# A change to a kernel

A Trainium2 kernel in Tile. Each change is traced through the code before it is run; then its result is given, and at the end why.

## The inputs

From the reference program:

~~~python
D_MODEL = 1024
BATCH = 1
SEQ = 1024
DEPTH = 2
DEC_BATCH = 1
DEC_SEQ = 32
PAST_LEN = 256
CHUNK = 64
N_A = DEPTH // 2
N_B = DEPTH - N_A
POOL_WINDOWS = (2, 4, 8, 16)
POOL_GROUP = D_MODEL // 8
POOL_WIDTH = 4 * POOL_GROUP
POOL_HIST = max(POOL_WINDOWS) - 1
N_DIFF_HEADS = 4
DIFF_HEAD_DIM = D_MODEL // 16
DIFF_V_DIM = 2 * DIFF_HEAD_DIM
DIFF_Q_WIDTH = N_DIFF_HEADS * 2 * DIFF_HEAD_DIM
DIFF_OUT_WIDTH = N_DIFF_HEADS * DIFF_V_DIM
N_MEM = 256
N_MEM_HEADS = 4
MEM_HEAD_DIM = D_MODEL // 8
MEM_WIDTH = N_MEM_HEADS * MEM_HEAD_DIM
MIX_IN = POOL_WIDTH + MEM_WIDTH
MIX_OUT = POOL_WIDTH + MEM_WIDTH
D_FF = 4 * D_MODEL
Q_BLOCK = 128
EPS = 1e-6
kernel_name = "yoco_pool_diffattn_streaming_step"
_drawn_inputs = setup_inputs
def setup_inputs(seed: int = 0) -> dict:
    key = jax.random.key(seed)
    ks = iter(jax.random.split(key, 32))
    f32 = jnp.float32
    nrm = lambda shape, s=1.0: jax.random.normal(next(ks), shape, f32) * s
    gain = lambda shape: 1.0 + 0.05 * jax.random.normal(next(ks), shape, f32)
    return {
        "x_prompt": nrm((BATCH, SEQ, D_MODEL)),
        "x_sample": nrm((DEC_BATCH, DEC_SEQ, D_MODEL)),
        "mem_prompt": nrm((BATCH, N_MEM, D_MODEL)),
        "cache_k": nrm((DEC_BATCH, PAST_LEN, N_DIFF_HEADS, DIFF_V_DIM)),
        "cache_v": nrm((DEC_BATCH, PAST_LEN, N_DIFF_HEADS, DIFF_V_DIM)),
        "cache_mem_k": nrm((DEPTH, DEC_BATCH, N_MEM, N_MEM_HEADS, MEM_HEAD_DIM)),
        "cache_mem_v": nrm((DEPTH, DEC_BATCH, N_MEM, N_MEM_HEADS, MEM_HEAD_DIM)),
        "state_pool": nrm((N_A, DEC_BATCH, POOL_HIST, POOL_WIDTH)),
        "g_attn": gain((DEPTH, D_MODEL)),
        "w_in": nrm((DEPTH, D_MODEL, MIX_IN), D_MODEL ** -0.5),
        "w_out": nrm((DEPTH, MIX_OUT, D_MODEL), MIX_OUT ** -0.5),
        "g_mem": gain((DEPTH, D_MODEL)),
        "w_mem_kv": nrm((DEPTH, D_MODEL, 2 * MEM_WIDTH), D_MODEL ** -0.5),
        "g_ffn": gain((DEPTH, D_MODEL)),
        "w_ff1": nrm((DEPTH, D_MODEL, D_FF), D_MODEL ** -0.5),
        "w_ff2": nrm((DEPTH, D_FF, D_MODEL), D_FF ** -0.5),
        "w_pool": nrm((N_A, 4, POOL_GROUP, POOL_GROUP), POOL_GROUP ** -0.5),
        "pool_scale": gain((N_A, POOL_WIDTH)),
        "lambda_qk": nrm((N_B, 4, DIFF_HEAD_DIM), 0.1),
        "g_subln": gain((N_B, DIFF_V_DIM)),
        "g_kv": gain((D_MODEL,)),
        "w_kv": nrm((D_MODEL, 2 * N_DIFF_HEADS * DIFF_V_DIM), D_MODEL ** -0.5),
        "g_final": gain((D_MODEL,)),
    }
def setup_inputs(seed=0):
    import zlib
    import numpy as np
    out = dict(_drawn_inputs(seed))
    spreads = {}
    factors = {'g_subln': 4.257}
    for name, (base, spread) in spreads.items():
        noise = np.random.default_rng([zlib.crc32(name.encode()), seed]).standard_normal(out[name].shape)
        drawn = base * np.exp(spread * noise) if base else spread * noise
        out[name] = __import__('jax').numpy.asarray(drawn.astype(out[name].dtype))
    for name, factor in factors.items():
        out[name] = (out[name] * factor).astype(out[name].dtype)
    return out
~~~

## The kernel

This version passes the check below. Parts that the changes do not touch are left out, as marked.

~~~python
import math
from contextlib import ExitStack
import numpy as np
import concourse.bass as bass
import concourse.tile as tile
from concourse import mybir
F32 = mybir.dt.float32
F32R = mybir.dt.float32r
AF = mybir.ActivationFunctionType
ALU = mybir.AluOpType
AX = mybir.AxisListType
D = 1024
SEQ = 1024
NS = 32
NT = SEQ + NS
GW = 352
NG = 3
C = 8
PAST = 256
EPS = 1e-6
LAM_INIT = 0.8 - 0.6 * math.exp(-0.3)
SLOPES = [2.0 ** (-2 * (h + 1)) for h in range(4)]
SC_MEM = 128.0 ** -0.5
SC_DIFF = 64.0 ** -0.5
NB = 16
NW = 8
NRAW = 6
NWB = 14
STEPS = 44
LAG = 22
ORDER = (2, 0, 1)
YOFF = 896
GA, GM, GF, GKV, GFIN, PSC, GSUB = 0, 16, 32, 48, 56, 64, 68
class Kern:
    def __init__(self, ctx, tc, t):
        self.ctx, self.tc, self.nc, self.t = ctx, tc, tc.nc, t
    def mm3(self, ps, ah, al, bh, bl, first, last, more=False):
        mm = self.nc.tensor.matmul
        mm(ps, lhsT=ah, rhs=bh, start=first, stop=False, skip_group_check=more)
        mm(ps, lhsT=ah, rhs=bl, start=False, stop=False, skip_group_check=more)
        mm(ps, lhsT=al, rhs=bh, start=False, stop=last, skip_group_check=more)
    def split(self, hi, lo, src, lo_eng=None):
        self.nc.scalar.copy(hi, src)
        (lo_eng or self.nc.vector).tensor_tensor(lo, src, hi.bitcast(F32), ALU.subtract)
# ... lines 45 to 69 left out
    def raw_tile(self, src):
        raw = self.wpool.tile([128, 4, 128], F32, tag="wraw", name="wraw", bufs=NRAW)
        self.nc.sync.dma_start(raw.rearrange("p a b -> p (a b)"), src)
        return raw
    def weight_load(self):
        if self.wstop:
            return
        w = next(self.wlist, None)
        if w is None:
            self.wstop = True
        else:
            self.wraw.append(([self.raw_tile(w[0][:, 512 * a:512 * a + 512]) for a in range(2)],) + w[1:])
    def part(self, src, eng):
        pool, n = self.wdest
        hi = pool.tile([128, 4, 128], F32R, tag="whi", name="whi", bufs=n)
        lo = pool.tile([128, 4, 128], F32R, tag="wlo", name="wlo", bufs=n)
        self.nc.scalar.copy(hi, src)
        eng.tensor_tensor(lo, src, hi.bitcast(F32), ALU.subtract)
        return hi, lo
    def weight_split(self):
        nc = self.nc
        if not self.wraw:
            self.weight_load()
        if not self.wraw:
            return
        raws, gcol, eng = self.wraw.pop(0)
        if gcol is not None:
            for a, raw in enumerate(raws):
                g = self.gains[:, gcol + 4 * a:gcol + 4 * a + 4].unsqueeze(2).broadcast_to([128, 4, 128])
                nc.gpsimd.tensor_tensor(raw, raw, g, ALU.mult)
        self.wready.append([self.part(raw, eng) for raw in raws])
    def weight(self):
        while len(self.wready) < 1 + self.ahead:
            n = len(self.wready)
            self.weight_split()
            if len(self.wready) == n:
                break
        return self.wready.pop(0)
    def dense(self, ps, W, g):
        for _ in self.g_dense(ps, W, g):
            pass
    def g_dense(self, ps, W, g, chunks=range(C)):
        for c in chunks:
            hi, lo = W[c // 4]
            self.mm3(ps, hi[:, c % 4, :], lo[:, c % 4, :], self.xh[g][:, c, :], self.xl[g][:, c, :],
                     c == 0, c == C - 1)
            yield 0.45
        if chunks[-1] == C - 1:
            self.tick()
    def stile(self):
        return self.xtile() if self.xbanks else self.sctile()[:, :512]
    def xtile(self):
        return self.psum.tile([128, 512], F32, tag="xb", name="xb", bufs=4)
    def banks(self, name, xbanks):
        self.xbanks = xbanks
        return self.tc.tile_pool(name=name, bufs=1, space=bass.MemoryType.PSUM, reuse_waits="tile")
    def mmtile(self):
        return self.psum.tile([128, 512], F32, tag="mm", name="mm", bufs=2)
    def dntile(self):
        return self.psum.tile([128, 512], F32, tag="dn", name="dn", bufs=2)
    def sctile(self):
        return self.psum.tile([128, 1024], F32, tag="sc", name="sc", bufs=2)
    def alloc_x(self, g):
        h = self.xpool.tile([128, C, GW], F32R, tag=f"xh{g}", name=f"xh{g}")
        l = self.xpool.tile([128, C, GW], F32R, tag=f"xl{g}", name=f"xl{g}")
        self.xh[g], self.xl[g] = h, l
    def after(self, tiles, fn):
        self.pend.append([tiles, fn])
    def tick(self):
        due = [x for x in self.pend if x[0] <= 1]
        self.pend = [[n - 1, fn] for n, fn in self.pend if n > 1]
        for _, fn in due:
            fn()
    def sumsq_add(self, acc, x, first, pool, N=GW, tag="sq", eng=None):
        nc = self.nc
        if first:
            nc.scalar.activation(acc, x, AF.Square)
            return
        sq = pool.tile([128, N], F32, tag=tag, name="sq", bufs=2)
        nc.scalar.activation(sq, x, AF.Square)
        (eng or nc.vector).tensor_tensor(acc, acc, sq, ALU.add)
    def rstd(self, acc, n, r, pool=None, tile=None, out=False):
        nc = self.nc
        N = r.shape[-1]
        ps = (tile or self.stile)()[:, :N]
# ... lines 155 to 157 left out
        y = (pool or self.base).tile([128, N], F32, tag="rs_y", name="rs_y", bufs=1)
        nc.scalar.activation(y, ps, AF.Ln, bias=self.epsc, scale=1.0 / n)
# ... lines 160 to 165 left out
    def new_rs(self, g):
        self.rs[g] = self.xpool.tile([128, GW], F32, tag=f"rs{g}", name=f"rs{g}")
        return self.rs[g]
    def take(self, x, g, c, gcol=None, pool=(1, 3, 5)):
        h, lo = self.xh[g][:, c, :], self.xl[g][:, c, :]
        if gcol is None:
            self.split(h, lo, x, self.nc.gpsimd if c in pool else self.nc.vector)
            return
        gain = self.gains[:, gcol + c:gcol + c + 1]
        self.nc.scalar.mul(h, x, gain)
        self.nc.vector.scalar_tensor_tensor(lo, x, gain, h.bitcast(F32), ALU.mult, ALU.subtract)
    def setup(self):
        nc, t, ctx, tc = self.nc, self.t, self.ctx, self.tc
        self.done = set()
        self.pu, self.pend, self.last_exp, self.last_add = {}, [], None, None
        self.wlist, self.wraw, self.wready, self.ahead, self.wstop = self.weights(), [], [], 1, False
        self.base = ctx.enter_context(tc.tile_pool(name="base", bufs=1))
        self.dram = ctx.enter_context(tc.tile_pool(name="dram", bufs=1, space=bass.MemoryType.DRAM))
        nc.scalar.preload_act_table_set("natural_log_exp_and_others")
        self.wpool = ctx.enter_context(tc.tile_pool(name="wpool", bufs=1))
        self.wdest = self.wpool, NW
        self.xpool = ctx.enter_context(tc.tile_pool(name="xpool", bufs=1))
        self.xh, self.xl, self.rs = [None] * NG, [None] * NG, [None] * NG
        b = self.base
        self.gains = b.tile([128, 69], F32, name="gains")
        nc.sync.dma_start(self.gains, t["gains"])
        self.ones = b.tile([128, 128], F32, name="ones")
        nc.vector.memset(self.ones, 1.0)
        self.epsc = b.tile([128, 1], F32, name="epsc")
        nc.vector.memset(self.epsc, EPS)
        self.kscr = [[self.dram.tile([128, 256], F32, name=f"kscr{l}{h}") for h in range(4)] for l in range(2)]
        self.vscr = [[self.dram.tile([128, 2, 128], F32, name=f"vscr{l}{h}") for h in range(4)] for l in range(2)]
        self.oscr = [[self.dram.tile([128, NT], F32, name=f"oscr{l}{c}") for c in range(8)] for l in range(2)]
        self.xscr = [self.dram.tile([128, C, GW], F32, name=f"xscr{g}") for g in range(NG)]
    def setup_late(self, b):
        nc, t = self.nc, self.t
        self.dtab = b.tile([128, 1152], F32R, name="dtab")
        self.slid = b.tile([128, 4, 128], F32R, name="slid")
        self.dists = b.tile([128, 288], F32, name="dists")
        self.claim(b, (("os", 512, 2),))
        nc.sync.dma_start(self.dists, t["dists"])
        for i in range(0, 1152, 384):
            dt = b.tile([128, 384], F32, tag="os", name="dt", bufs=2)
# ... lines 209 to 212 left out
        lq = b.tile([128, 388], F32, tag="os", name="lq", bufs=2)
# ... lines 214 to 221 left out
        self.lam = b.tile([128, 1], F32, name="lam")
        nc.vector.tensor_scalar(self.lam, ex[:, 0:1], ex[:, 1:2], LAM_INIT, ALU.subtract, ALU.add)
        self.gsub = b.tile([128, 1], F32, name="gsub")
        nc.vector.tensor_scalar(self.gsub, self.gains[:, GSUB:GSUB + 1], 1.0 - LAM_INIT, None, ALU.mult)
    def mem_load(self, p):
        self.mx = p.tile([128, C, 256], F32, name="memx", tag="memx")
        self.nc.sync.dma_start(self.mx, self.t["mem"])
    def mem_rstd(self, p):
        self.mr = p.tile([128, 256], F32, tag="mr", name="mr")
        acc = p.tile([128, 256], F32, tag="mks", name="macc", bufs=2)
        for c in range(C):
            self.sumsq_add(acc, self.mx[:, c, :], c == 0, p, 256, "mvs", self.nc.gpsimd)
        self.rstd(acc, D, self.mr)
    def mem_gain(self, l, p):
        for _ in self.mem_gains(l, p):
            pass
    def mem_gains(self, l, p):
        nc = self.nc
        self.mh = p.tile([128, C, 256], F32R, tag="mh", name="mh")
        self.ml = p.tile([128, C, 256], F32R, tag="ml", name="ml")
        for c in range(C):
            k = GM + 8 * l + c
            g = self.gains[:, k:k + 1]
            nc.scalar.mul(self.mh[:, c, :], self.mx[:, c, :], g)
            nc.vector.scalar_tensor_tensor(self.ml[:, c, :], self.mx[:, c, :], g, self.mh[:, c, :].bitcast(F32),
                                           ALU.mult, ALU.subtract)
            yield
    def mem_parts(self, p):
        yield from self.mem_gains(0, p)
        self.mem_rstd(p)
    def mem_kv(self, l, j, p):
        nc, t = self.nc, self.t
        W = self.weight()
        ps = self.dntile()[:, :256]
# ... lines 256 to 260 left out
        s = p.tile([128, 256], F32, tag="mks", name="mks", bufs=2)
# ... lines 262 to 267 left out
    def mem_v(self, l, j, s, p):
        nc, t = self.nc, self.t
        pt = self.dntile()[:, :256]
        for a in range(2):
            nc.tensor.transpose(pt[:, 128 * a:128 * a + 128], s[:, 128 * a:128 * a + 128], self.ident)
        s2 = p.tile([128, 2, 128], F32, tag="mvs", name="mvs", bufs=2)
        nc.scalar.copy(s2.rearrange("p a b -> p (a b)"), pt)
        nc.sync.dma_start(t["mem_v"][l, j - 4], s2)
        nc.sync.dma_start(self.vscr[l][j - 4], s2)
    def mem_project(self, l, h, p, out, qs, gate=()):
        nc = self.nc
        W = self.weight()
        for key in gate:
            yield from self.until(key)
        q = [self.qp.tile([128, 2, 512], F32R, tag="q", name="mq", bufs=self.nq) for a in range(2)]
        for g in range(NG):
            ps = self.dntile()[:, :GW]
            yield from self.g_dense(ps, W, g)
            qf = p.tile([128, GW], F32, tag="qf", name="qf", bufs=2)
            nc.vector.tensor_tensor(qf, ps, self.rs[g], ALU.mult)
# ... lines 288 to 295 left out
    def mem_load_kv(self, l, h, p):
        nc, t = self.nc, self.t
        kr = p.tile([128, 256], F32, tag="mkr", name="mkr", bufs=1)
        nc.sync.dma_start(kr, self.kscr[l][h])
        k = p.tile([128, 2, 256], F32R, tag="mk", name="mk", bufs=self.nmk)
        v = p.tile([128, 2, 2, 128], F32R, tag="mv", name="mv", bufs=self.nmk)
        self.split(k[:, 0], k[:, 1], kr)
        vr = p.tile([128, 2, 128], F32, tag="mkr", name="mvr", bufs=1)
        nc.sync.dma_start(vr, self.vscr[l][h])
        self.split(v[:, 0], v[:, 1], vr)
        return k, v
    def mem_scores(self, p, kv, q, key):
# ... lines 308 to 310 left out
        for i in range(4):
            qc = slice(128 * i, 128 * i + 128)
            self.mm3(sc[:, 256 * i:256 * i + 256], q[:, 0, qc], q[:, 1, qc], k[:, 0], k[:, 1], True, True)
            if i < 3:
                yield 0.33
# ... lines 316 to 322 left out
    def mem_values(self, l, h, half, p, kv, pr):
# ... lines 324 to 326 left out
        for a in range(2):
# ... lines 328 to 331 left out
            ph = p.tile([128, 512], F32R, tag="aTh", name="aTh", bufs=2)
            pl = p.tile([128, 512], F32R, tag="aTl", name="aTl", bufs=2)
            self.split(ph, pl, pt)
            parts.append((ph, pl))
            yield 0.6
        po = self.mmtile()
        for a in range(2):
            self.mm3(po, v[:, 0, a], v[:, 1, a], parts[a][0], parts[a][1], a == 0, a == 1)
            yield 0.65
        o = p.tile([128, 512], F32, tag="os", name="mo", bufs=2)
        nc.scalar.copy(o, po)
        nc.sync.dma_start(self.oscr[l][4 + h][:, 512 * half:512 * half + 512], o)
    def mem_sample(self, l, p, qs):
        nc, t = self.nc, self.t
        kc = self.qp.tile([128, 4, 256], F32, tag="q", name="mkc", bufs=self.nq)
        vc = self.qp.tile([128, 4, 2, 128], F32, tag="q", name="mvc", bufs=self.nq)
# ... lines 348 to 351 left out
        for h in range(4):
            nc.tensor.matmul(sc[NS * h:NS * h + NS, :256], lhsT=qs[:, h, :], rhs=kc[:, h, :], start=True, stop=True)
        pr, rs = self.softmax(p, sc, 128, 1, 256, SC_MEM)
        nc.gpsimd.tensor_scalar(pr, pr, rs[:, 0:1], 1.0, ALU.mult, ALU.mult)
# ... lines 356 to 359 left out
        aT = p.tile([128, 256], F32, tag="aTh", name="msT", bufs=2)
        nc.scalar.copy(aT, pt)
        yield from self.wait(2)
        po = self.mmtile()[:, :128]
        for h in range(4):
            for a in range(2):
                b = 128 * a + NS * h
                nc.tensor.matmul(po[:, NS * h:NS * h + NS], lhsT=vc[:, h, a, :], rhs=aT[:, b:b + NS],
                                 start=a == 0, stop=a == 1)
        o = p.tile([128, 4, NS], F32, tag="os", name="oss", bufs=2)
        nc.scalar.copy(o.rearrange("p a b -> p (a b)"), po)
        for h in range(4):
            nc.sync.dma_start(self.oscr[l][4 + h][:, SEQ:], o[:, h, :])
        yield 0.6
    def mem_unit(self, l, p, fill, qq, sample):
        for h in range(4):
            self.need(fill, qq, h)
            with self.tc.issue_after(self.last_exp.ins) if self.last_exp else ExitStack():
                kv = self.mem_load_kv(l, h, p)
            self.last_exp = None
            if h == 3:
                self.side.append(sample)
            for half in range(2):
                yield from self.backlog(2)
                yield from self.mem_scores(p, kv, qq[h][half], ("m", l, h, half))
                self.later(3, self.mem_values(l, h, half, p, kv, self.mem_pr))
    def until(self, key):
        while key not in self.done:
            yield None
    def wait(self, w):
        while w > 0:
            yield 1.0
            w -= 1.0
    def drive(self, units, fill, ratio):
        self.queue, self.side, self.round = [], [], 0
        for unit in units:
            while self.step(unit, fill, ratio):
                pass
        idle = iter(())
        while self.queue or self.side:
            self.step(idle, fill, ratio)
    def step(self, unit, fill, ratio):
        w = next(unit, None)
        alive = w is not None
        owed = w or 0.0
# ... lines 405 to 425 left out
    def weave(self, main, other):
        for i, w in enumerate(main):
            yield w
            if i % 2:
                next(other, None)
        for _ in other:
            pass
    def backlog(self, n):
        while len(self.queue) > n:
            yield 0.3
    def later(self, rounds, gen):
        self.queue.append((self.round + rounds, gen))
    def need(self, fill, where, k):
        while k not in where:
            t = next(fill, 0.0)
            assert t is not None or k in where
    def softmax(self, p, sc, P, n, W, scale, tag="pA3"):
        nc = self.nc
        st = p.tile([128, 16], F32, tag="st", name="st", bufs=4)
        pr = p.tile([128, n * W], F32, tag=tag, name="pr", bufs=2)
        nc.vector.tensor_reduce(st[:P, 0:n], sc[:P, :n * W].rearrange("p (a b) -> p a b", a=n), AX.X, ALU.max)
        nc.vector.tensor_scalar(st[:P, 4:4 + n], st[:P, 0:n], -scale, None, ALU.mult)
        for i in range(n):
            s = slice(W * i, W * i + W)
            nc.scalar.activation(pr[:P, s], sc[:P, s], AF.Exp, bias=st[:P, 4 + i:5 + i], scale=scale,
                                 accum_out=st[:P, 8 + i:9 + i])
        nc.vector.reciprocal(st[:P, 12:12 + n], st[:P, 8:8 + n])
        return pr, st[:, 12:16]
    def pool_tile(self, g):
        nc, t = self.nc, self.t
        U = self.qp.tile([128, 30 + SEQ + NS], F32, tag="q", name="U", bufs=self.nq)
        nc.gpsimd.memset(U[:, 0:15], 0.0)
        nc.sync.dma_start(U[:, 15 + SEQ:30 + SEQ], t["hist"][g])
        return U
    def pool_dense(self, W, U, gg, tile=None):
        nc = self.nc
        ps = (tile or self.dntile)()[:, :GW]
        yield from self.g_dense(ps, W, gg)
        n = min(GW, SEQ - gg * GW)
        nc.vector.tensor_tensor(U[:, 15 + gg * GW:15 + gg * GW + n], ps[:, :n], self.rs[gg][:, :n], ALU.mult)
        if n < GW:
            nc.vector.tensor_tensor(U[:, 30 + SEQ:], ps[:, n:], self.rs[gg][:, n:], ALU.mult)
    def pool_project(self, g, p):
        W = self.weight()
        U = self.pool_tile(g)
        for gg in range(NG):
            yield from self.pool_dense(W, U, gg)
        self.pu[g] = U
    def pool_diff(self, g, p, U, out):
        nc, t = self.nc, self.t
        w = 2 << g
        E = 30 + SEQ + NS
# ... lines 478 to 481 left out
        for k in range(g + 1):
            lo, sh = (2 << k) - 1, 1 << k
            dst = self.qp.tile([128, E], F32, tag="q", name="S", bufs=self.nq)
# ... lines 485 to 488 left out
        e = p.tile([128, 16], F32, tag="edge", name="edge", bufs=1)
# ... lines 490 to 496 left out
        dh = self.qp.tile([128, NT], F32R, tag="q", name="dh", bufs=self.nq)
        dl = self.qp.tile([128, NT], F32R, tag="q", name="dl", bufs=self.nq)
# ... lines 499 to 503 left out
    def pool_out(self, g, p, d):
        dh, dl = d
        nc = self.nc
        sc = self.gains[:, PSC + g:PSC + g + 1]
        for gg in range(NG):
            s = slice(gg * GW, (gg + 1) * GW)
            ps = self.mmtile()[:, :GW]
            self.mm3(ps, self.wph[:, g, :], self.wpl[:, g, :], dh[:, s], dl[:, s], True, True)
            o = p.tile([128, GW], F32, tag="os", name="po", bufs=2)
            nc.scalar.mul(o, ps, sc)
            nc.sync.dma_start(self.oscr[0][g][:, s], o)
            yield 0.45
    def mix0(self, U, mp):
        nc, t = self.nc, self.t
        with self.tc.tile_pool(name="att0", bufs=1, reuse_waits="tile") as p:
            qs = p.tile([128, 4, NS], F32, name="mqs")
            self.claim(p, (("qf", GW, 2), ("st", 16, 4), ("pA3", 1024, 2), ("aTh", 512, 2), ("aTl", 512, 2),
                           ("mkr", 256, 1), ("mk", 512, 1), ("mv", 512, 1), ("os", 512, 2)))
            self.icnt = p.tile([128, 16], F32, name="icnt")
            nc.sync.dma_start(self.icnt, t["icnt"])
            W = [self.weight() for _ in range(2)]
# ... lines 525 to 529 left out
            wr = p.tile([128, 4, 128], F32, tag="pA3", name="wpr", bufs=2)
            self.wph = mp.tile([128, 4, 128], F32R, tag="wph", name="wph")
            self.wpl = mp.tile([128, 4, 128], F32R, tag="wpl", name="wpl")
# ... lines 533 to 536 left out
    def claim(self, p, tags):
        for tag, n, bufs in tags:
            p.tile([128, n], F32, tag=tag, name=tag, bufs=bufs)
    def mix0_drive(self, p, mp, dd, qq, qs, U):
        fill = self.fill0(p, mp, dd, qq, qs, U)
        self.drive([self.mem_unit(0, p, fill, qq, self.mem_sample(0, p, qs))], fill, 1.9)
        for w in fill:
            assert w is not None
    def fill0(self, p, mp, dd, qq, qs, U):
        def kv(*js):
            for j in js:
                yield from self.mem_kv(0, j, mp)
# ... lines 549 to 567 left out
    def diff_project(self, h, p, out, smp):
        nc, t = self.nc, self.t
        W = self.weight()
        kst = self.pd.tile([128, NT], F32, tag="kst", name="kst", bufs=1)
        for g in ORDER if h == 0 else range(NG):
            ps = self.dntile()[:, :GW]
            yield from self.g_dense(ps, W, g)
            nc.vector.tensor_tensor(kst[:, g * GW:(g + 1) * GW], ps, self.rs[g], ALU.mult)
        nc.sync.dma_start(t["kT"][h], kst)
        W = self.weight()
        if h:
            yield from self.until(("v", h - 1))
        vst = self.pd.tile([128, NT], F32, tag="vst", name="vst", bufs=1)
        for g in range(NG):
            ps = self.dntile()[:, :GW]
            yield from self.g_dense(ps, W, g)
            nc.vector.tensor_tensor(vst[:, g * GW:(g + 1) * GW], ps, self.rs[g], ALU.mult)
        nc.sync.dma_start(t["vT"][h], vst)
        W = self.weight()
        Q = []
        for g in range(NG):
            ps = self.dntile()[:, :GW]
            yield from self.g_dense(ps, W, g)
            qf = p.tile([128, GW], F32, tag="qf", name="qf", bufs=2)
            nc.vector.tensor_tensor(qf, ps, self.rs[g], ALU.mult)
# ... lines 593 to 595 left out
            while lo < end:
# ... lines 597 to 599 left out
                if len(Q) == n:
                    Q.append(self.qp.tile([128, 2, 2, 256], F32R, tag="q", name="Q", bufs=self.nq))
# ... lines 602 to 614 left out
    def diff_keys(self, h, d, p, smp):
        nc = self.nc
        kst = d["kst"]
        KS = self.pd.tile([128, 2, SEQ], F32R, tag="ks", name="KS", bufs=1)
# ... lines 619 to 627 left out
    def diff_vals(self, h, d, p, smp):
        nc = self.nc
        vst = d["vst"]
        V = self.pd.tile([128, 2, 8, 128], F32R, tag="v", name="V", bufs=1)
# ... lines 632 to 645 left out
    def combine(self, p, P, W, p0, p1, r0, lr1):
        nc = self.nc
        nc.scalar.mul(p1[:P, :W], p1[:P, :W], lr1)
        nc.vector.scalar_tensor_tensor(p0[:P, :W], p0[:P, :W], r0, p1[:P, :W], ALU.mult, ALU.subtract)
    def diff_scores(self, h, pair, p, d, A):
# ... lines 651 to 653 left out
        KS = d["KS"]
        for i in (2 * pair, 2 * pair + 1):
            qc = slice((i % 2) * 128, (i % 2) * 128 + 128)
            Wi = max(256, 128 * (i + 1))
            st = self.pd.tile([128, 8], F32, tag="std", name="std", bufs=4)
            prs = []
            for c in range(2):
# ... lines 661 to 664 left out
                for k in range(0, Wi, n):
                    y = k - 128 * i + YOFF
                    o = sc[:, k:k + n]
                    nc.tensor.matmul(o, lhsT=self.slid[:, h, :], rhs=self.dtab[:, y:y + n], start=True, stop=False)
                    nc.tensor.matmul(o, lhsT=q[:, c, 0, qc], rhs=KS[:, c, k:k + n], start=False, stop=False)
                    nc.tensor.matmul(o, lhsT=q[:, c, 1, qc], rhs=KS[:, c, k:k + n], start=False, stop=True)
                nc.vector.tensor_reduce(st[:, c:c + 1], sc, AX.X, ALU.max)
                nc.vector.tensor_scalar(st[:, 2 + c:3 + c], st[:, c:c + 1], -SC_DIFF, None, ALU.mult)
                if c:
                    pr = p.tile([128, Wk], F32, tag="p1", name="pr", bufs=1)
                else:
                    pr = (p if pair % 2 else self.pd).tile([128, Wk], F32, tag=f"pA{2 + pair % 2}", name="pr", bufs=2)
# ... lines 677 to 690 left out
    def diff_values(self, h, pair, p, d, A):
        nc = self.nc
        V = d["V"]
        nk = 2 * (pair + 1)
        po = None
        for kk in range(0, nk + 2, 2):
            if kk:
                if po is None:
                    po = self.mmtile()[:, :256]
                for a in range(2):
                    k = kk - 2 + a
                    self.mm3(po, V[:, 0, k, :], V[:, 1, k, :], ah[:, 256 * a:256 * a + 256],
                             al[:, 256 * a:256 * a + 256], k == 0, k == nk - 1)
            if kk < nk:
                pt = self.mmtile()
# ... lines 706 to 710 left out
                ah = p.tile([128, 512], F32R, tag="aTh", name="aTh", bufs=2)
                al = p.tile([128, 512], F32R, tag="aTl", name="aTl", bufs=2)
                self.split(ah, al, pt)
                yield 0.9
        of = p.tile([128, 256], F32, tag="of", name="of", bufs=2)
        nc.scalar.copy(of, po)
        s = slice(256 * pair, 256 * pair + 256)
        self.side.append(self.subln(p, of, 256, lambda o: nc.sync.dma_start(self.oscr[1][h][:, s], o)))
        yield 0.6
    def subln(self, p, of, n, store):
        nc = self.nc
        sq = p.tile([128, n], F32, tag="sq", name="sq", bufs=1)
        nc.scalar.activation(sq, of, AF.Square)
        yield from self.wait(2)
        r = p.tile([128, n], F32, tag="rs_r", name="rs_r", bufs=1)
        self.rstd(sq, 128, r, p, self.mmtile)
        nc.vector.scalar_tensor_tensor(of, of, self.gsub, r, ALU.mult, ALU.mult)
        store(of)
        yield 0.4
    def diff_sample(self, p, smp):
        nc, t = self.nc, self.t
        sc = self.sctile()
        kv = self.pd.tile([128, 2, 4, 256], F32, tag="ks", name="kvc", bufs=1)
# ... lines 734 to 737 left out
        for h in range(4):
            for c in range(2):
                b = slice(64 * c, 64 * c + 64)
                o = sc[NS * h:NS * h + NS, 512 * c:512 * c + 288]
                nc.tensor.matmul(o[:, :256], lhsT=smp["q"][b, h, :], rhs=kc[b, h, :], start=True, stop=True)
                nc.tensor.matmul(o[:, 256:], lhsT=smp["q"][b, h, :], rhs=smp["k"][b, h, :], start=True, stop=True)
            yield 1.0
        sb = self.pd.tile([128, 2 * 288], F32, tag="pA2", name="sb", bufs=2)
# ... lines 746 to 756 left out
        aT = p.tile([128, 384], F32, tag="aTh", name="dsT", bufs=2)
        nc.scalar.copy(aT[:, :256], pt[:, :256])
        nc.scalar.copy(aT[:NS, 256:], pt[:NS, 256:384])
        yield from self.wait(2)
        po = self.mmtile()[:, :128]
        for h in range(4):
            o = po[:, NS * h:NS * h + NS]
            for a in range(2):
                b = 128 * a + NS * h
                nc.tensor.matmul(o, lhsT=vc[:, h, a, :], rhs=aT[:, b:b + NS], start=a == 0, stop=False)
            nc.tensor.matmul(o, lhsT=smp["v"][:, h, :], rhs=aT[:NS, 256 + NS * h:256 + NS * h + NS],
                             start=False, stop=True)
        of = p.tile([128, 128], F32, tag="of", name="ofs", bufs=2)
        nc.scalar.copy(of, po)
        yield 0.6
        def store(o):
            for h in range(4):
                nc.sync.dma_start(self.oscr[1][h][:, SEQ:], o[:, NS * h:NS * h + NS])
        yield from self.subln(p, of, 128, store)
    def diff_unit(self, p, fill, dd, smp):
        for h in range(4):
# ... lines 778 to 783 left out
            for pair in range(4):
                A = []
# ... lines 786 to 789 left out
    def mix1(self):
        self.nq, self.nmk = 4, 1
        with self.tc.tile_pool(name="attd", bufs=1, reuse_waits="tile") as self.pd, \
                self.tc.tile_pool(name="att1", bufs=1, reuse_waits="tile") as p:
# ... lines 794 to 802 left out
            smp = {"q": p.tile([128, 4, NS], F32, name="qsd"), "k": p.tile([128, 4, NS], F32, name="ksd"),
                   "v": p.tile([NS, 4, 128], F32, name="vsd")}
            qs = p.tile([128, 4, NS], F32, name="mqs")
            fill = self.fill1(p, dd, qq, smp, qs)
            self.drive([self.diff_unit(p, fill, dd, smp), self.mem_unit(1, p, fill, qq, self.mem_sample(1, p, qs))], fill, 0.8)
    def fill1(self, p, dd, qq, smp, qs):
        for h in range(4):
            yield from self.diff_project(h, p, dd, smp)
        gates = [[("s", 3, 1)], [("s", 3, 3)], [("m", 1, 0, 1)], [("m", 1, 1, 1)]]
        for h in range(4):
            yield from self.mem_project(1, h, p, qq, qs, gates[h])
    def tail(self, l):
        nc, t = self.nc, self.t
        xin = t["xT"] if l == 0 else self.xscr
        with self.tc.tile_pool(name=f"s{l}", bufs=1, reuse_waits="tile") as sp, \
                self.tc.tile_pool(name=f"ff{l}", bufs=1, reuse_waits="tile") as p:
            o = [sp.tile([128, C, GW], F32, tag=f"s{g}", name=f"o{g}") for g in range(NG)]
# ... lines 820 to 827 left out
            x = [p.tile([128, C, GW], F32, name=f"x{g}") for g in range(NG)]
# ... lines 829 to 834 left out
            with self.tc.tile_pool(name=f"out{l}", bufs=1, reuse_waits="tile") as po:
                self.claim(po, (("whi", 512, 2), ("wlo", 512, 2), ("xf", 4 * GW, 4)))
                self.project(l, sp, p, po, x, acc)
            with self.tc.tile_pool(name=f"h2{l}", bufs=1, reuse_waits="tile") as ph:
                self.claim(ph, (("ws", 512, 3),) + tuple((k, GW, 1) for k in ("b11", "b12", "b21", "b22", "g1")))
                self.ff(l, sp, p, ph, x, acc)
    def sum_tile(self, p, g):
        pool = p if g < 2 else self.xpool
        return pool.tile([128, GW], F32, tag=f"acc{g}", name=f"acc{g}")
    def bank(self):
        self.turn += 1
        if self.turn < 8:
            return (self.xtile if self.turn < 4 else self.dntile if self.turn < 6 else self.mmtile)()[:, :GW]
        return (self.dntile, self.dntile, self.mmtile, self.mmtile)[self.turn % 4]()[:, :GW]
    def project(self, l, sp, p, po, x, acc):
        nc = self.nc
        self.turn = -1
        def added(g, j, ps):
            nc.vector.tensor_tensor(x[g][:, j, :], x[g][:, j, :], ps, ALU.add)
            self.sumsq_add(acc[g], x[g][:, j, :], j == first[g], p, eng=nc.gpsimd if g < 1 else None)
        first = (0, 0, 3)
        W = {j: self.weight() for j in range(3)}
        open_ = [(g, j, self.bank()) for g in range(2) for j in range(3)]
        for cs in (range(7), range(7, 8)):
            for g, j, ps in open_:
                for _ in self.g_dense(ps, W[j], g, cs):
                    pass
                if cs[-1] == 7:
                    added(g, j, ps)
        self.ahead = 0
        for j in range(3, 8):
            self.wdest = (po, 2) if j == 3 else (self.wpool, NW)
            W[j] = self.weight()
        for g in range(2):
            for j in range(3, 8):
                ps = self.bank()
                self.dense(ps, W[j], g)
                added(g, j, ps)
            if g == 0:
                self.after(1, lambda: self.operands0(l, sp, po, x[0], acc[0]))
        more = self.operands1(l, sp, p, po, x[1], acc[1])
        for n, j in enumerate((3, 4, 5, 6, 7, 0, 1, 2)):
            ps = self.bank()
            self.dense(ps, W[j], 2)
            added(2, j, ps)
            if n < 3:
                self.wdest = (po, 2) if n == 0 else (self.wpool, NW)
                W[n] = self.weight()
            if n:
                next(more, None)
        for _ in more:
            pass
        self.ahead = 1
        self.weight_load()
    def norm(self, l, g, x, c, out):
        k = GF + 8 * l + c
        self.nc.vector.scalar_tensor_tensor(out, x[:, c, :], self.gains[:, k:k + 1], self.rs[g], ALU.mult, ALU.mult)
        return out
    def operand(self, name, pool, tag):
        self.X[name] = pool.tile([128, 2, 4, GW], F32R, tag=tag, name=name)
    def put(self, name, s, src, pool=False):
        self.split(self.X[name][:, 0, s, :], self.X[name][:, 1, s, :], src[:, s, :], self.nc.gpsimd if pool else None)
    def normed(self, l, g, x, half, po):
        out = po.tile([128, 4, GW], F32, tag="xf", name="xf", bufs=4)
        for c in range(0, 4, 2):
            for i in (c, c + 1):
                self.norm(l, g, x, 4 * half + i, out[:, i, :])
            yield out, slice(c, c + 2)
    def operands0(self, l, sp, po, x, acc):
        self.rs[0] = self.rstd(acc, D, self.new_rs(0), out=True)
        self.X, self.x0 = {}, []
        for half, name in enumerate(("B11", "B21")):
            self.operand(name, sp, f"s{half}")
            for out, s in self.normed(l, 0, x, half, po):
                self.put(name, s, out)
            self.x0.append(out)
    def operands1(self, l, sp, p, po, x, acc):
        def sub(out, a, b):
            for s in (slice(0, 2), slice(2, 4)):
                self.nc.vector.tensor_tensor(out[:, s], a[:, s], b[:, s], ALU.subtract)
                yield s
        b11, b21 = self.x0
        self.rs[1] = self.rstd(acc, D, self.new_rs(1), out=True)
        self.operand("B22", sp, "s2")
        for name, tag in (("T1", "xh0"), ("T2", "xl0"), ("T3", "xh1"), ("T4", "xl1")):
            self.operand(name, self.xpool, tag)
        for b22, s in self.normed(l, 1, x, 1, po):
            self.put("B22", s, b22)
        yield
        for b12, s in self.normed(l, 1, x, 0, po):
            pass
        for name, out, a, b in (("T1", b11, b12, b11), ("T3", b12, b22, b12), ("T2", b22, b22, b11),
                                ("T4", b21, b21, b22)):
            yield
            for s in sub(out, a, b):
                self.put(name, s, out)
    def operands2(self, l, ph, x, acc):
        self.rs[2] = self.rstd(acc, D, self.new_rs(2), out=True)
        yield
        self.alloc_x(2)
        for c in range(C):
            xg = self.norm(l, 2, x, c, ph.tile([128, GW], F32, tag="h2h", name="xf", bufs=5))
            self.split(self.xh[2][:, c, :], self.xl[2][:, c, :], xg, self.nc.gpsimd if c % 2 else None)
            yield
    def ff(self, l, sp, p, ph, x, acc):
        self.l, self.p, self.ph = l, p, ph
        self.at, self.jobs = 0, []
        self.wdest = self.wpool, NW
        self.raws, self.A, self.H = {}, {}, {}
        for b in range(NB):
# ... lines 945 to 957 left out
        for _ in self.ff1_first():
            self.pos()
            if self.at > 4:
                next(third, None)
        second = self.second(x)
        for b in range(1, NB):
            for _ in self.ff1(b):
                self.pos()
                if self.at > STEPS + LAG:
                    next(second, None)
        for _ in second:
            pass
        while self.jobs:
            self.jobs.pop(0)[1]()
        self.wstop = False
        self.ff2_last(l, p, x)
    def second(self, x):
        for b in range(NWB):
            yield from self.ff2_pair(b, x)
    def job(self, at, fn):
        self.jobs.append((at, fn))
    def pos(self):
        self.at += 1
        while self.jobs and self.jobs[0][0] <= self.at:
            self.jobs.pop(0)[1]()
    def block(self, kind, b, k):
        u, i = (k % 2, k // 2) if kind == "a" else (k // 2, k % 2)
        src = self.t["w_ff1" if kind == "a" else "w_ff2"][32 * self.l + 2 * b + i]
        self.raws[kind, b, k] = self.raw_tile(src[:, 512 * u:512 * u + 512])
    def plan_weights(self, kind, b, at, loads, sums, parts):
        nc = self.nc
        S = {}
        def raw(k):
            return self.raws[kind, b, k]
        def add(k):
            S[k] = S[2] if k == 4 else self.ph.tile([128, 4, 128], F32, tag="ws", name="ws", bufs=3)
            x, y, op = ((2, 3, ALU.add), (1, 0, ALU.subtract), (0, 2, ALU.subtract), (1, 2, ALU.subtract))[k - 1]
            x = S[1] if k == 2 else raw(x)
            y = S[2] if k == 4 else raw(y)
            nc.vector.tensor_tensor(S[k], x, y, op)
        def part(k):
            src = S[int(k[1])] if k[0] == "S" else raw(("A11", "A12", "A21", "A22").index(k))
            self.A[kind, b, k] = self.part(src, self.low(kind, k))
# ... lines 1001 to 1012 left out
    def low(self, kind, k):
        return self.nc.vector
    def role(self, k, b=0):
        pool, tag, bufs = {"p1": (self.xpool, "rs0", 1), "u2": (self.xpool, "rs1", 1), "G2": (self.xpool, "rs2", 1),
                           "T4": (self.xpool, "acc2", 1), "u3": (self.p, "acc0", 1), "T1": (self.p, "acc1", 1),
                           "T2": (self.p, "sq", 2), "T3": (self.p, "sq", 2),
                           "G1": (self.ph, "g1", 1) if b % 2 else (self.base, "rs_y", 1)}.get(
            k, (self.ph, k.lower(), 1))
        return pool.tile([128, GW], F32, tag=tag, name=k.lower(), bufs=bufs)
    def hidden(self, b, k, src, h=None):
        h = h or self.role(k, b)
        self.nc.scalar.activation(h, src, AF.Relu)
        self.nc.scalar.activation(h, h, AF.Square)
        self.H[b][k] = h
    def steps(self, ps, b, a, x, first=True, last=True, more=False):
        hi, lo = self.A["a", b, a]
        for c in range(4):
            if isinstance(x, int):
                bh, bl = self.xh[2][:, 4 * x + c, :], self.xl[2][:, 4 * x + c, :]
            else:
                bh, bl = self.X[x][:, 0, c, :], self.X[x][:, 1, c, :]
            self.mm3(ps, hi[:, c, :], lo[:, c, :], bh, bl, first and c == 0, last and c == 3, more)
            yield
    def onto(self, ps, b, a, x):
        yield from self.steps(ps, b, a, x, first=False, more=True)
    def plain(self, ps, b, i):
        for n in (0, 1) if i == 1 else (1, 0):
            yield from self.steps(ps, b, f"A{i}{n + 1}", n, n == i - 1, n != i - 1)
        self.hidden(b, f"G{i}", ps)
    def copy(self, k, ps):
        out = self.role(k)
        self.nc.scalar.copy(out, ps)
        return out
    def sum_of(self, b, k, x, ps):
        h = self.role(k)
        self.nc.vector.tensor_tensor(h, x, ps, ALU.add)
        self.hidden(b, k, h, h)
    def ff1(self, b):
        u, z = self.D[b % 2], self.D[1 - b % 2]
        self.H[b] = {}
        yield from self.steps(u, b, "A11", "B11")
        p1 = self.copy("p1", u)
        yield from self.plain(z, b, 1)
        yield from self.onto(u, b, "S2", "T2")
        u2 = self.copy("u2", u)
        yield from self.steps(z, b, "A12", "B21")
        self.sum_of(b, "B11", p1, z)
        yield from self.onto(u, b, "S3", "T3")
        u3 = self.copy("u3", u)
        yield from self.steps(z, b, "S1", "T1")
        self.sum_of(b, "B22", u3, z)
        yield from self.onto(u, b, "A22", "T4")
# ... lines 1065 to 1068 left out
    def ff1_first(self):
        u, z = self.D
        m = [self.mmtile()[:, :GW] for _ in range(2)]
        self.H[0] = {}
        yield from self.steps(u, 0, "A11", "B11")
        p1 = self.copy("p1", u)
        yield from self.steps(m[0], 0, "A12", "B21")
        self.sum_of(0, "B11", p1, m[0])
        yield from self.steps(z, 0, "S1", "T1")
        yield from self.onto(u, 0, "S2", "T2")
        u2 = self.copy("u2", u)
        yield from self.steps(m[1], 0, "S4", "B22")
        b12 = self.role("B12")
        self.nc.vector.tensor_tensor(b12, u2, m[1], ALU.add)
# ... lines 1083 to 1091 left out
    def hidden_part(self, b, k, place=None):
        if place is None:
            t = ("h2", 5) if k[0] != "G" else (k.lower(), 1)
            hi = self.ph.tile([128, GW], F32R, tag=t[0] + "h", name="h2h", bufs=t[1])
            lo = self.ph.tile([128, GW], F32R, tag=t[0] + "l", name="h2l", bufs=t[1])
        else:
            hi, lo = place[:, 0], place[:, 1]
        self.split(hi, lo, self.H[b][k], self.nc.gpsimd)
        self.H[b][k, "p"] = hi, lo
    def plan_hidden(self, b, at):
        def sub(out, a, c):
            h = self.H[b]
            h[out] = self.role(out)
            self.nc.gpsimd.tensor_tensor(h[out], h[a], h[c], ALU.subtract)
        for k, o in (("B11", -7), ("G1", -3), ("G2", -2), ("B22", 4), ("B21", 5), ("T2", 9), ("T1", 13), ("T3", 14),
                     ("T4", 33)):
            self.job(at + o, lambda k=k: self.hidden_part(b, k))
        for o, out, a, c in ((-27, "T1", "B12", "B11"), (-25, "T2", "B22", "T1"), (-23, "T3", "B22", "B12"),
                             (2, "T4", "B21", "T2")):
            self.job(at + o, lambda out=out, a=a, c=c: sub(out, a, c))
    def ff2_pair(self, b, x):
        nc = self.nc
        H = self.H[b]
        X = [self.xtile()[:, :GW] for _ in range(4)]
        def add(g, j, u, ps):
            xj = x[g][:, j + 4 * u, :]
            nc.vector.tensor_tensor(xj, xj, ps, ALU.add)
        def product(ps, a, k, j, first=True, last=True, more=False):
            hi, lo = self.A["r", b, a]
            self.mm3(ps, hi[:, j, :], lo[:, j, :], *H[k, "p"], first, last, more)
        def chain(a, k, j, g, u, first=False):
            product(X[j], a, k, j, first, True, not first)
            yield
            add(g, j, u, X[j])
        def plain(u, a1, a2, j):
            ps = self.mmtile()[:, :GW]
            product(ps, a1, "G1", j, True, False)
            yield
            product(ps, a2, "G2", j, False, True)
            yield
            add(2, j, u, ps)
        for j in range(4):
            yield from chain("A11", "B11", j, 0, 0, True)
        for j in range(4):
            yield from plain(0, "A11", "A12", j)
# ... lines 1137 to 1143 left out
        Y = {}
        for n, j in ((1, 0), (0, 0), (1, 1), (0, 1), (2, 0), (0, 2), (2, 1), (1, 2), (0, 3), (1, 3), (2, 2), (2, 3)):
# ... lines 1146 to 1151 left out
            else:
                product(Y[j], "S4", "B22", j, False, True, True)
            yield
            add(1, j, 2 - n, Y[j])
# ... lines 1156 to 1159 left out
    def plan_last(self, sp):
        place = []
        def late(k):
            n = len(place) % 4
            t = sp.tile([128, 4, 2, GW], F32R, tag=f"s{len(place) // 4}", name="h2") if n == 0 else place[-1]
            place.append(t)
            self.hidden_part(NB - 1, k, t[:, n])
        at = STEPS * (NB - 1)
# ... lines 1168 to 1178 left out
    def row(self, b, k):
        self.A["r", b, k] = self.part(self.raws["r", b, k], self.low("r", k))
    def ff2_last(self, l, p, x):
# ... lines 1182 to 1184 left out
        for g in ORDER:
            if l == 0:
                self.alloc_x(g)
            for j in range(8):
# ... lines 1189 to 1196 left out
                if l and g == ORDER[-1] and j == 7:
                    sq = p.tile([128, GW], F32, tag="sq", name="sq", bufs=2)
# ... lines 1199 to 1216 left out
    def finish(self, l, g, p, x, acc):
        nc = self.nc
        r = self.new_rs(g)
        self.rstd(acc, D, r)
        if l:
            for c in range(C):
                e = nc.gpsimd if g != ORDER[-1] or c % 3 == 2 else nc.vector
                e.tensor_tensor(x[:, c, :], x[:, c, :], r, ALU.mult)
                nc.sync.dma_start(self.t["y"][g, :, c], x[:, c, :])
    def x_dma(self, g, xg):
        nc, t = self.nc, self.t
        for a in range(4):
            nc.sync.dma_start(xg[:, 2 * a:2 * a + 2], t["xT"][g, :, 2 * a:2 * a + 2])
    def x_split(self, g, xg):
        self.alloc_x(g)
        for c in range(C):
            self.take(xg[:, c, :], g, c, GA)
    def x_rstd(self, g, xg, p):
        nc = self.nc
        acc = [p.tile([128, GW], F32, tag=f"acc{i}", name=f"acc{g}{i}", bufs=2) for i in range(2)]
        for c in range(C):
# ... lines 1238 to 1241 left out
            else:
                sq = p.tile([128, GW], F32, tag="sqp", name="sqp", bufs=2)
# ... lines 1244 to 1246 left out
    def start(self):
        nc, t, tc = self.nc, self.t, self.tc
        with tc.tile_pool(name="pre", bufs=1, reuse_waits="tile") as pre:
            x = [pre.tile([128, C, GW], F32, name=f"x{g}") for g in reversed(range(NG))][::-1]
# ... lines 1251 to 1255 left out
            self.ident = self.base.tile([128, 128], F32, name="ident")
# ... lines 1257 to 1265 left out
    def run(self):
        self.setup()
        self.nq, self.nmk = 6, 1
        with self.tc.tile_pool(name="mem", bufs=1, reuse_waits="tile") as mp:
            self.claim(mp, (("wph", 512, 1), ("wpl", 512, 1), ("memx", 2048, 1), ("mh", 2048, 1), ("ml", 2048, 1),
                            ("mr", 256, 1), ("mks", 256, 2), ("mvs", 256, 2)))
            with self.tc.tile_pool(name="mq0", bufs=1, reuse_waits="tile") as self.qp:
                U = [self.pool_tile(g) for g in range(2)]
# ... lines 1274 to 1282 left out
def _tables():
    ident = np.eye(128, dtype=np.float32)
    pidx = np.arange(128)[:, None]
    y = np.arange(1152)[None, :] - YOFF
    dtab = -np.abs(pidx - y).astype(np.float32)
    vis = (y // 64) <= (pidx // 64)
    dtab = np.where(vis, dtab, np.float32(-2.0 ** 100)).astype(np.float32)
    dists = -np.abs(PAST + np.arange(NS)[:, None] - np.arange(PAST + NS)[None, :]).astype(np.float32)
    dists = np.concatenate([dists * np.float32(8.0 * s) for s in SLOPES])
    icnt = np.broadcast_to((1.0 / np.arange(1, 17, dtype=np.float32)).astype(np.float32), (128, 16))
    return {"ident": ident, "dtab": dtab, "dists": dists, "icnt": np.ascontiguousarray(icnt)}
def _pack_in(w):
    d, n = w.shape
    return w.reshape(d // 128, 128, n // 128, 128).transpose(2, 1, 0, 3).reshape(n // 128, 128, d)
def _tokens(xp, xs):
    x = np.concatenate([xp[0], xs[0]], axis=0)
    return x.reshape(NG, GW, C, 128).transpose(0, 3, 2, 1)
def _cols(*vs):
    return np.concatenate([np.asarray(v).reshape(-1, 128).T for v in vs], axis=1)
def kernel(**inputs):
# ... lines 1303 to 1326 left out
    for k, v in arr.items():
        v = np.ascontiguousarray(v)
        arrays["in_" + k] = v
        t[k] = nc.dram_tensor("in_" + k, v.shape, mybir.dt.from_np(v.dtype), kind="ExternalInput").ap()
    for k, s in outs.items():
        t[k] = nc.dram_tensor("out_" + k, s, F32, kind="ExternalOutput").ap()
# ... lines 1333 to 1347 left out
~~~

## The check

Each version is built for the chip and then run in the instruction-level simulator with its race detector on. The run must end, and the outputs must be finite and agree with the reference within bounds. A version can fail by a data race, a semaphore race, a deadlock, NaN or inf, wrong values, a read of memory that it has not written, or a refusal by the build. The simulator fills memory that was never written with NaN and refuses most reads of bytes that still belong to an earlier tile. Tile gives a tile its slot at its first write; tiles of one tag take their slots in the order in which the code first writes them, while other ready work may be reordered; a deadlock over slots is found when the kernel is built. The race detector takes semaphore waits and drains, with what follows from them, as order. Queue order serves between TensorE's matmuls and transposes, except in the row-tile case below; on another engine it does not order a compute instruction's write after an earlier compute instruction's read, whatever the distance. It also counts as data races, when nothing orders them, two engines on one PSUM bank and 32-partition quadrant, reads included; two matmuls from different row tiles of one tiling mode into one bank and quadrant; and two Pool instructions in which different Q7 cores both read or both write the same 16 partitions, the cores being counted from each operand's start partition. A wait on an engine's compute instruction covers its earlier compute instructions. Most reads of SBUF or PSUM bytes last written under another tensor's name are refused, padding included.

## Change 1, to the kernel above

~~~diff
--- before.py
+++ after.py
@@ -38,7 +38,7 @@
         mm = self.nc.tensor.matmul
         mm(ps, lhsT=ah, rhs=bh, start=first, stop=False, skip_group_check=more)
         mm(ps, lhsT=ah, rhs=bl, start=False, stop=False, skip_group_check=more)
-        mm(ps, lhsT=al, rhs=bh, start=False, stop=last, skip_group_check=more)
+        self.last_mm = mm(ps, lhsT=al, rhs=bh, start=False, stop=last, skip_group_check=more)
     def split(self, hi, lo, src, lo_eng=None):
         self.nc.scalar.copy(hi, src)
         (lo_eng or self.nc.vector).tensor_tensor(lo, src, hi.bitcast(F32), ALU.subtract)
@@ -105,8 +105,11 @@
             if len(self.wready) == n:
                 break
         return self.wready.pop(0)
-    def dense(self, ps, W, g):
-        for _ in self.g_dense(ps, W, g):
+    def dense(self, ps, W, g, turn=False):
+        steps = self.g_dense(ps, W, g)
+        with self.tc.issue_after(self.last_mm.ins) if turn else ExitStack():
+            next(steps)
+        for _ in steps:
             pass
     def g_dense(self, ps, W, g, chunks=range(C)):
         for c in chunks:
@@ -863,22 +866,22 @@
                     added(g, j, ps)
         self.ahead = 0
         for j in range(3, 8):
-            self.wdest = (po, 2) if j == 3 else (self.wpool, NW)
+            self.wdest = (po, 2) if j == 7 else (self.wpool, NW)
             W[j] = self.weight()
         for g in range(2):
             for j in range(3, 8):
                 ps = self.bank()
-                self.dense(ps, W[j], g)
+                self.dense(ps, W[j], g, True)
                 added(g, j, ps)
             if g == 0:
                 self.after(1, lambda: self.operands0(l, sp, po, x[0], acc[0]))
         more = self.operands1(l, sp, p, po, x[1], acc[1])
         for n, j in enumerate((3, 4, 5, 6, 7, 0, 1, 2)):
             ps = self.bank()
-            self.dense(ps, W[j], 2)
+            self.dense(ps, W[j], 2, True)
             added(2, j, ps)
             if n < 3:
-                self.wdest = (po, 2) if n == 0 else (self.wpool, NW)
+                self.wdest = self.wpool, NW
                 W[n] = self.weight()
             if n:
                 next(more, None)
~~~

### Trace

1. The hunks in order.
- `mm3`: stores the third matmul as `self.last_mm`. No buffer changes.
- `dense`: with `turn`, the first step of `g_dense` is traced under `issue_after(self.last_mm.ins)`. This touches TensorE order.
- `project`, j loop: the split that goes to `(po, 2)` moves from the call at j=3 to the call at j=7. Tags `whi`/`wlo` in `wpool` (`NW` = 8 slots each) and in `po` (2 slots each).
- `project`, two `dense` calls get `turn=True`. PSUM tags `dn`, `mm`.
- `project`, third-group loop: the split at n=0 moves from `po` to `wpool`.

2. Is `last_mm` set before use? The `open_` loop calls `g_dense`, and so `mm3`, before the first `dense(..., True)`. The code already uses `.ins` on `self.last_exp`, and the builder of a matmul returns an instruction in the same way; the line assigning `last_exp` is left out. The added edge is NoSync, from TensorE instructions to an earlier TensorE instruction. `next(steps)` runs chunk c=0 up to `yield 0.45`, three matmuls; `tick` runs only after chunk 7, outside the block. Start flags are unchanged: `c == 0` still gives `start=True`.

3. What order do the edges force? The first matmul of each dense has `start=True` into `ps` and the following 23 accumulate into the same `ps`, so each dense begins after the last matmul of the one traced before it. The chain is (g0, j3..7), (g1, j3..7), then (g2, j = 3,4,5,6,7,0',1',2'). The first edge points at the last matmul of `open_`, (g1, j2, chunk 7). The other open groups end at matmuls traced earlier, which depend on nothing later.

4. Which weight is split in which call? Each weight takes two `whi` and two `wlo` tiles, one per `raw`, so 8 slots hold four weights and `po` holds one. `ahead` is 1 on entry, as `setup` and the end of `project` set it; lines of `tail`, `mix0`, `mix1` and `weights` are left out. `weight()` fills `wready` to `1 + ahead` and pops one. So after `W = {j: self.weight() for j in range(3)}` W0, W1, W2 are popped and W3 is already split, all in `wpool`: 8 of 8 slots. Then `self.ahead = 0`. At j=3 `wready` holds W3, `len < 1` is false, nothing is split. At j=4, 5, 6, 7 the call splits W4, W5, W6, W7 under the `wdest` set on that trip.

5. A count that disagrees with the passing code. By step 4, the old `(po, 2) if j == 3` splits nothing into `po`, and W4..W7 all go to `wpool`. W0..W2 are released after `open_`, three weights of room, so W4, W5, W6 fit beside W3. W7 would need W3 released, whose last reader is (g2, j3), which follows the g0 and g1 j7 denses only in trace order. Without edges the scheduler could run (g1, j3) and (g2, j3) early, limited by PSUM tag order: `bank()` turns 6, 7 give `mm`, then `dn, dn, mm, mm` by `turn % 4`. (g0, j7) is turn 10, tag `mm`; (g2, j3) is turn 16, tag `dn`; the `dn` turns before it are 8, 9, 12, 13, that is (g0, j5), (g0, j6), (g1, j4), (g1, j5), none needing W7. So the old code resolves by reordering, and the count stands. The other possibility is that `wready` is empty at j=3, because left-out lines set `wstop` or `ahead`; step 7 covers it.

6. New code, with W3 split ahead. W4, W5, W6 take the slots of W0..W2 as their readers finish in `open_`. W7 goes to `po`, fresh after `self.claim(po, (("whi", 512, 2), ...` which writes nothing. All five weights of j=3..7 are resident: 8 slots in `wpool`, 2 in `po`. The chain g0, g1 runs with no slot wait on weights. In the last loop: n=0 runs (g2, j3), which is W3's last reader, then `W[0] = self.weight()` splits W0' into `wpool`, needing the two slots W3 just freed. n=1 frees W4 for W1', n=2 frees W5 for W2'. W0' is first read at n=5, after n=0 in the chain. No cycle arises from the forced order.

7. New code, with `wready` empty at j=3. W3, W4, W5, W6 go to `wpool` and W7 to `po`. W3 takes the fourth pair, W4..W6 wait on W0..W2. The residency is the same as in step 6, so both readings give the same slot picture.

8. Can the in-order ScalarE, VectorE and GpSimd work block the chain? The splits `self.nc.scalar.copy(hi, src)` and `eng.tensor_tensor(lo, ...)` for W4..W6 wait only on `open_` matmuls. The W0' split waits on (g2, j3), which needs its `dn` bank, turn 16, freed by `added` of turn 12, a VectorE add traced before that split. Raw tiles: `NRAW` = 6, two per weight, loaded in `weight_split` when `wraw` is empty; `wraw` slots free when the split reads them, and those splits wait only on the conditions above. Every wait points backward in trace order.

9. The other matmuls in the window. `operands0` and `operands1` call `rstd`, whose middle lines are left out; it takes `stile`, tag `xb` or `sc`. `operands0` fires from `tick` at the end of (g1, j3), and its matmul needs `acc[0]`, complete after (g0, j7) is added. It is not a `mm3`, so no chain edge involves it unless the left-out lines call `mm3`, and then the edge still points backward.

10. Slots overwritten by the operands. `operand(name, sp, f"s{half}")` and `T1..T4` on `xh0`, `xl0`, `xh1`, `xl1` need earlier tiles of those tags released. `xh0`/`xl0` are read last by (g0, j7) and `xh1`/`xl1` by (g1, j7), both earlier in the chain than the g2 denses, and both able to run now that W7 has its own slots. Tile waits for release before the first write.

11. Later users of the tags. W6, W0', W1', W2' occupy `wpool` at the end; `ff` sets `self.wdest = self.wpool, NW` and its parts wait for those releases at n=3, 5, 6, 7, all traced earlier. The `po` tile W7 is last read at n=4, inside the `with` of `po`. Between j=7 and n=0 `wdest` stays `(po, 2)`, but no `weight()` call lies there: `dense`, `added` and the operand routines split no weight. Space is unchanged, since `po` already claims two slots of each tag.

12. Values. The same weights meet the same `xh[g]`, `xl[g]` in the same accumulation order per bank; only storage and issue order move. PSUM banks come from the unchanged `bank()`, all full-array matmuls on one engine, and evacuation stays under Tile's dependencies.

13. Weighing. No fault certain on any schedule was found. The riskiest new access is the W0' write into `wpool` at n=0 under the forced TensorE order; `self.dense(ps, W[j], 2, True)` for j=3 is traced just before it and frees the slots, and `(po, 2) if j == 7` keeps W7 from needing them. The remaining risk is a slot deadlock from an occupant of `wpool` set up in left-out lines. The version is expected to pass.

Verdict before the run: it passes the check (chance of passing: 85 in 100).

### Result

The version passed the check. It also gave the right result on a Trainium2 chip.

## Why change 1 passed

A near version deadlocked:

~~~text
DeadlockException: Deadlock detected!
Tile whi_2922 (needed by I-2924, InstTensorCopy from kernel.py::86) is waiting for a slot of tag 'whi' (without tag= or offset=, a tile's tag is its name) of pool 'wpool' (bufs=8); all of that tag's slots are held by whi_2704, whi_2708, whi_2886, whi_2890, whi_2898, whi_2902, whi_2910, whi_2914.
Tile wraw_3579 (needed by I-3580, InstDMACopy from kernel.py::72) is waiting for a slot of tag 'wraw' (without tag= or offset=, a tile's tag is its name) of pool 'wpool' (bufs=6); all of that tag's slots are held by wraw_2918, wraw_2920, wraw_3318, wraw_3320, wraw_3383, wraw_3385.
[cut]
~~~

From that version to this one:

~~~diff
--- before.py
+++ after.py
@@ -867,5 +867,5 @@
         self.ahead = 0
         for j in range(3, 8):
-            self.wdest = (po, 2) if j == 3 else (self.wpool, NW)
+            self.wdest = (po, 2) if j == 7 else (self.wpool, NW)
             W[j] = self.weight()
         for g in range(2):
@@ -882,5 +882,5 @@
             added(2, j, ps)
             if n < 3:
-                self.wdest = (po, 2) if n == 0 else (self.wpool, NW)
+                self.wdest = self.wpool, NW
                 W[n] = self.weight()
             if n:
~~~

The place most likely to break is the `whi`/`wlo` tags of `wpool`. `NW` = 8 slots at two tiles per weight hold four weights. `issue_after(self.last_mm.ins)` now keeps the dense groups after `open_` in trace order on TensorE, so (g0, j7) must run before (g2, j3), the last reader of W3. The deciding rule: a tile needs a free slot of its tag, as the message puts it, and a slot frees only after its tile's last access, here its last reader. W3..W7 must therefore all be resident, five weights in all. `(po, 2) if j == 7` gives W7 its own two slots.

The near version kept `j == 3`. With W3 already split ahead, that call splits nothing into `po`, so W7 asks `wpool`. The message matches: `whi_2922` waits on eight holders. An older pair, `whi_2704` and `whi_2708`, is likely W3; three pairs from `whi_2886` to `whi_2914` are likely W4..W6. The six held `wraw` slots likely follow from that stall. The unchanged kernel also has `j == 3`; without the edges, the scheduler likely ran (g2, j3) and (g2, j4) early and freed W4, whose remaining readers (g1, j4) and (g2, j4) use `dn` banks (turns 12 and 17).

`self.wdest = self.wpool, NW` at n=0 is safe because W3 frees at n=0. Through `po`, W0' would wait for W7's last reader at n=4; that variant is not run. A chip run also gave the right result.

The trace in hindsight. Step 6 decided it, on the count of steps 4 and 5: four weights in `wpool`, W7 in `po`. Step 5's bank turns recount correctly (10 is `mm`; 8, 9, 12, 13, 16 are `dn`). Step 5 is false where it lets (g1, j3) run early and has W7 need W3 released: (g1, j3) is turn 11, tag `mm`, and is first written after turn 10, (g0, j7), which reads W7. By the tag order only W4 can be freed before W7 is split in the old code.

Step 4 rested on left-out lines for `ahead`. The near message settles it in favour of step 6 over step 7: with `wready` empty at j=3, `j == 3` would have put W3 in `po` and left room. Steps 2 and 9 rested on left-out lines (`last_exp`, `rstd`), and the pass settles them, as it settles step 13's doubt about an unseen `wpool` occupant. The order that the old kernel's build chose is not printed.

To carry over. When a change forces TensorE order with `issue_after`, recount the tiles of each weight tag that must be live at once in the forced order against `bufs`. Find which `weight()` call actually splits under each `wdest`, since look-ahead shifts it.
